# A change to a kernel

A Trainium2 kernel in raw Bass. Each change is traced through the code before it is run; then its result is given, and at the end why.

## The inputs

From the reference program:

~~~python
D_MODEL = 1024
BATCH = 1
SEQ = 256
DEPTH = 2
DEC_BATCH = 8
DEC_SEQ = 1
PAST_LEN = 2048
PAGE_SIZE = 128
MIX_DIM = 2 * D_MODEL
RWKV_DIM = MIX_DIM // 2
RWKV_HEAD = 64
RWKV_HEADS = RWKV_DIM // RWKV_HEAD
DECAY_LORA = 64
AAA_LORA = 64
GATE_LORA = 160
RWKV_PROJ = 3 * RWKV_DIM + DECAY_LORA + AAA_LORA + GATE_LORA
RWKV_GN_EPS = 64e-5
SC_DIM = MIX_DIM // 4
SC_WIDTH = 3
SC_PROJ = 3 * SC_DIM
SSM_DIM = MIX_DIM // 4
SSM_HEADDIM = 64
SSM_HEADS = SSM_DIM // SSM_HEADDIM
SSM_GROUPS = 2
SSM_STATE = 128
SSM_CONV = 4
SSM_CONV_DIM = SSM_DIM + 2 * SSM_GROUPS * SSM_STATE
SSM_PROJ = SSM_DIM + SSM_CONV_DIM + SSM_HEADS
SSD_CHUNK = 128
IN_COLS = RWKV_PROJ + SC_PROJ + SSM_PROJ
D_FF = 2816
NORM_EPS = 1e-6
kernel_name = 'hymba_rwkv7_shortconv_mamba2_macaron_step'
~~~

The reference program's inputs, by name, type and shape:

~~~text
x_prompt: float32 [1, 256, 1024]
x_sample: float32 [8, 1, 1024]
state_rwkv_shift: float32 [2, 8, 3360]
state_rwkv_wkv: float32 [2, 8, 16, 64, 64]
state_sc_buf: float32 [2, 8, 2, 512]
state_ssm_conv: float32 [2, 8, 3, 1024]
state_ssm: float32 [2, 8, 8, 64, 128]
norm_ffn1: float32 [2, 1024]
ffn1_w_in: float32 [2, 1024, 5632]
ffn1_w_out: float32 [2, 2816, 1024]
norm_mix: float32 [2, 1024]
w_in: float32 [2, 1024, 6440]
rwkv_mu: float32 [2, 3360]
rwkv_w0: float32 [2, 1024]
rwkv_w2: float32 [2, 64, 1024]
rwkv_a0: float32 [2, 1024]
rwkv_a2: float32 [2, 64, 1024]
rwkv_g2: float32 [2, 160, 1024]
rwkv_k_k: float32 [2, 1024]
rwkv_k_a: float32 [2, 1024]
rwkv_r_k: float32 [2, 16, 64]
rwkv_ln_w: float32 [2, 1024]
rwkv_ln_b: float32 [2, 1024]
sc_conv_w: float32 [2, 3, 512]
sc_norm: float32 [2, 512]
ssm_conv_w: float32 [2, 4, 1024]
ssm_conv_b: float32 [2, 1024]
ssm_dt_bias: float32 [2, 8]
ssm_A_log: float32 [2, 8]
ssm_D: float32 [2, 8]
ssm_norm: float32 [2, 512]
w_out: float32 [2, 2048, 1024]
norm_ffn2: float32 [2, 1024]
ffn2_w_in: float32 [2, 1024, 5632]
ffn2_w_out: float32 [2, 2816, 1024]
norm_final: float32 [1024]
~~~

## The kernel

This version passes the check below. Parts that the changes do not touch are left out, as marked.

~~~python
from contextlib import ExitStack
import numpy as np
import concourse.bass as bass
from concourse import mybir
F32 = mybir.dt.float32
F32R = mybir.dt.float32r
ALU = mybir.AluOpType
ACT = mybir.ActivationFunctionType
AX = mybir.AxisListType
P = 128
D = 1024
T = 256
NS = 8
N = T + NS
DEPTH = 2
KT = D // P
FF = 2816
FT = FF // P
HS = 64
RT = 8
# ... lines 21 to 28 left out
C = 64
NCH = T // C
# ... lines 31 to 37 left out
ROWS_B = (("sc_conv_w", 12), ("sc_norm", 4), ("ssm_conv_w", 32), ("ssm_conv_b", 8), ("ssm_norm", 4))
COL = {}
# ... lines 40 to 45 left out
def shape_constants():
    i = np.arange(P)
    same = (i[:, None] // C) == (i[None, :] // C)
    parts = {}
    parts["ident"] = np.eye(P)
# ... lines 51 to 61 stand in the diff
                                   np.where(i[None, :] >= i[:, None], 0.0, -1e30)], 1)
    one = np.zeros((P, 8, P))
    pair = np.zeros((P, 4, P))
    for h in range(8):
        one[h, h] = 1.0
        pair[h, h // 2, (h % 2) * HS:(h % 2 + 1) * HS] = 1.0
    parts["row8"] = one.reshape(P, -1)
    parts["pair8"] = pair.reshape(P, -1)
    parts["scan"] = np.tile((np.arange(C + 1) > 0) * 1.0, NCH)[None, :].repeat(P, 0)
    at, where = 0, {}
# ... lines 72 to 75 left out
CONST_WHERE = shape_constants()[1]
class Stage:
    def __init__(self, nc, tag):
        self.nc, self.tag, self.ctx, self.sems, self.named = nc, tag, ExitStack(), [], {}
    def __enter__(self):
        return self
    def sem(self, name):
        s = self.ctx.enter_context(self.nc.semaphore(f"{self.tag}_{name}"))
        self.sems.append(s)
        return s
    def s(self, name):
        if name not in self.named:
            self.named[name] = self.sem(name)
        return self.named[name]
    def sb(self, name, shape, dt=F32):
        return self.ctx.enter_context(self.nc.sbuf_tensor(f"{self.tag}_{name}", shape, dt))
# ... lines 92 to 99 left out
class Stream:
# ... lines 101 to 123 left out
        for (k, c0, w), src in self.pieces[p]:
# ... lines 125 to 143 left out
    def product(self, pe, n, out, x_hi, x_lo, start=True, stop=True):
        _, _, w, k = self.halves[n]
        pe.wait_ge(self.hi_ready, n + 1)
        pe.wait_ge(self.lo_ready[n % 2], n // 2 + 1)
        s = n % self.RING
        for j in range(k):
            pe.matmul(out, self.hi[:, s, j, 0:w], x_hi[:, j], start=start and j == 0, stop=False)
            pe.matmul(out, self.hi[:, s, j, 0:w], x_lo[:, j], start=False, stop=False)
            mm = pe.matmul(out, self.lo[:, s, j, 0:w], x_hi[:, j], start=False, stop=stop and j == k - 1)
        mm.then_inc(self.used, 1)
class Env:
    def const(self, name):
        at, n = CONST_WHERE[name]
        return self.cst[:, at:at + n]
# ... lines 158 to 198 left out
def ffn_stage(nc, env, layer, tag, gain, w_in, w_out):
    with Stage(nc, tag) as st:
        KP = FT // 2
# ... lines 202 to 214 left out
        ws = Stream(st, KP, pieces, halves)
# ... lines 216 to 222 left out
        IN = 2 * FT
        OUT = len(halves)
        with nc.Block() as block:
# ... lines 226 to 258 left out
            def _(dve):
# ... lines 260 to 281 left out
                for mt in range(KT):
                    c, off = mt // 2, mt % 2
# ... lines 284 to 291 left out
            def _(pe):
# ... lines 293 to 301 left out
                for n in range(IN, OUT):
                    c, kh, off = (n - IN) // 4, (n - IN) // 2 % 2, n % 2
                    mt = 2 * c + off
# ... lines 305 to 308 left out
def load_stage(nc, env, d):
    with Stage(nc, "load") as st:
        xp = st.sb("x_rows", [P, 2, D])
        xs = st.sb("x_sample_rows", [NS, D])
# ... lines 313 to 338 left out
def vector_stage(nc, env, layer, d):
    with Stage(nc, "vec") as st:
# ... lines 341 to 344 left out
        zeroed, landed = st.sem("rows_zeroed"), st.sem("rows_landed")
# ... lines 346 to 348 left out
        for which, group in ((0, ROWS_A), (1, ROWS_B)):
            for name, n in group:
                src = d[name][layer]
                at = COL[name] - which * P
                if name in ("rwkv_r_k", "sc_conv_w", "ssm_conv_w"):
                    src = src.rearrange("a b -> (a b)")
# ... lines 355 to 364 left out
        ps = env.ps
        nb = sum(n for _, n in ROWS_B)
# ... lines 367 to 420 left out
        ps = env.ps
# ... lines 422 to 469 left out
        pieces, halves, tiles = [], [], []
# ... lines 471 to 484 left out
        ws = Stream(st, KT, pieces, halves)
# ... lines 486 to 489 left out
        zeroed, prev_in, act_read = st.sem("zeroed"), st.sem("prev_in"), st.sem("act_read")
        last_in, shifted, mu_done = st.sem("last_in"), st.sem("shifted"), st.sem("shift_mu_done")
        H = len(halves)
        ps = env.ps
# ... lines 494 to 576 left out
def short_mixers_stage(nc, env, mix, layer, d):
    with Stage(nc, "ssm") as st:
        s, ps = st.s, env.ps
        ident, ones, mean = env.const("ident"), env.const("ones"), env.const("mean")
# ... lines 581 to 587 left out
        one_row, cum = st.sb("one_row", [8, T]), st.sb("cum", [8, T])
        das = st.sb("dt_sample", [8, 2 * NS])
        tok = st.sb("tok_cum_dt", [P, 4, 8])
# ... lines 591 to 605 left out
        with nc.Block() as block:
# ... lines 607 to 628 left out
            def _(pool):
# ... lines 630 to 633 left out
                for m in range(4):
                    dec = spread[:, m, 0:NS].unsqueeze(2).to_broadcast([P, NS, P])
                    pool.tensor_tensor(hst[:, m], hst[:, m], dec, ALU.mult).then_inc(s("hst_decayed"), 1)
            @block.scalar
            def _(act):
# ... lines 639 to 665 left out
                for g in range(2):
                    act.wait_ge(s("ssm_ms"), g + 1)
                    act.wait_ge(s("sc_inv"), 1)
                    act.activation(root[:, g], ps[:, 4 + g, 0:N], ACT.Sqrt, bias=env.eps[:, 0:1],
                                   scale=D / 256).then_inc(s("ssm_root"), 1)
# ... lines 671 to 694 left out
                dve.tensor_copy(tok[:], ps[:, 4, 0:32].rearrange("p (a h) -> p a h", a=4)).then_inc(s("tok_in"), 1)
# ... lines 696 to 818 left out
            def _(pe):
# ... lines 820 to 898 left out
                for q in range(7):
                    if q >= 4:
                        pe.wait_ge(s("shift_rows_done"), q - 3)
                    for i in range(4 * q, min(4 * q + 4, XT)):
                        mm = pe.transpose(ps[0:9, 4 + q % 4, (i % 4) * P:(i % 4 + 1) * P], mix.last[:, i], ident)
                    mm.then_inc(s("shift_ps"), 1)
# ... lines 905 to 913 stand in the diff
        x_added = st.sem("x_added")
        with nc.Block() as block:
            @block.sync
            def _(sp):
                for p in range(len(pieces)):
                    ws.load(sp, p)
            @block.gpsimd
            def _(pool):
                for n in range(0, len(halves), 2):
                    ws.split_lo(pool, n)
            @block.scalar
# ... lines 925 to 933 stand in the diff
                        ws.split_lo(dve, n + 1)
                        ws.split_lo(dve, n + 3)
                    dve.wait_ge(ws.used, n + 1)
                    dve.tensor_tensor(env.x[:, mt], env.ps[:, mt % 4, 0:N], env.x[:, mt], ALU.add).then_inc(x_added, 1)
# ... lines 938 to 949 stand in the diff
    mix = Mix()
    def make(ctx, name, shape, dt=F32):
        return ctx.enter_context(nc.sbuf_tensor(name, shape, dt))
    with ExitStack() as ctx:
        mix.xs = make(ctx, "xs", [P, XT, N])
        mix.last = make(ctx, "last_rows", [P, XT, 9])
        mix.ys_hi = make(ctx, "y_short_hi", [P, MT - RT, N], F32R)
        mix.ys_lo = make(ctx, "y_short_lo", [P, MT - RT, N], F32R)
        with ExitStack() as short:
            mix.sc = make(short, "sc_proj", [P, 12, N])
            mix.z = make(short, "z", [P, 4, N])
            mix.xbc = make(short, "xbc", [P, 8, 3 + N])
# ... lines 962 to 969 stand in the diff
    with ExitStack() as ctx:
        def make(name, shape, dt=F32):
            return ctx.enter_context(nc.sbuf_tensor(name, shape, dt))
        mix.kkn = make("kk_normed", [P, RT, N])
        mix.nb = make("minus_b", [P, RT, N])
        mix.cum = make("cum_decay", [P, RT, NCH, C + 1])
        mix.sws = make("decay_gate_sample", [P, RT, NS])
        mix.g = make("gate", [P, RT, N])
        mix.bonus = make("bonus", [P, RT, N])
# ... lines 979 to 981 left out
def rwkv_prepare(nc, env, mix, layer, d):
    with Stage(nc, "rprep") as st:
        s, ps = st.s, env.ps
# ... lines 985 to 992 left out
        with nc.Block() as block:
# ... lines 994 to 1000 left out
            def _(pool):
                pool.memset(gates[:, :, :, 0:1], 0.0).then_inc(s("gates_zero"), 1)
                pool.memset(lnb[:], 0.5 * float(np.log(LN_SCALE))).then_inc(s("ln_bias"), 1)
            @block.scalar
            def _(act):
                act.activation(mix.xs[0:64, 24], mix.xs[0:64, 24], ACT.Tanh).then_inc(s("lr_done"), 1)
                act.activation(mix.xs[:, 25], mix.xs[:, 25], ACT.Sigmoid).then_inc(s("lr_done"), 1)
                act.activation(mix.xs[0:32, 26], mix.xs[0:32, 26], ACT.Sigmoid).then_inc(s("lr_done"), 1)
                act.wait_ge(s("gates_zero"), 1)
                for p in range(RT):
                    w_ps, a_ps, g_ps = (ps[:, 2 * i + p % 2, 0:N] for i in range(3))
# ... lines 1012 to 1028 left out
            def _(pe):
                pe.wait_ge(s("lora_in"), 64)
                pe.wait_ge(s("lr_done"), 3)
                for p in range(RT):
                    w_ps, a_ps, g_ps = (ps[:, 2 * i + p % 2, 0:N] for i in range(3))
# ... lines 1034 to 1052 left out
            def _(dve):
# ... lines 1054 to 1059 left out
                for p in range(RT):
                    dve.tensor_tensor_scan(mix.cum[:, p].rearrange("p c t -> p (c t)"), env.const("scan"),
                                           gates[:, p].rearrange("p c t -> p (c t)"), 0.0, ALU.mult,
                                           ALU.add).then_inc(s("cum_done"), 1)
                dve.wait_ge(s("lora_read"), 3 * RT)
                for p in range(RT):
                    if p >= 2:
                        dve.wait_ge(s("k_done"), p - 1)
                    dve.tensor_scalar(fac[:, p % 2], mix.nb[:, p], env.col("rwkv_k_a", p), env.oka[:, p:p + 1],
                                      ALU.mult, ALU.add).then_inc(s("fac_done"), 1)
# ... lines 1070 to 1085 left out
                dve.tensor_tensor(mix.kkn[:], mix.kkn[:], nrm[:], ALU.mult).then_inc(s("kkn_done"), 1)
                dve.wait_ge(s("kkn_done"), 1)
                dve.scalar_tensor_tensor(out=mix.nb[:], in0=mix.kkn[:], scalar=-1.0, in1=mix.nb[:], op0=ALU.mult,
                                         op1=ALU.mult).then_inc(s("nb_done"), 1)
def rwkv_pairs(nc, env, mix, layer, d):
# ... lines 1091 to 1113 stand in the diff
                sp.wait_ge(s("fin_in"), 2 * RT)
                sp.dma_start(d["p_wkv"][layer, 0].rearrange("(m h) i j -> (h i) m j", h=2), fin[:]).then_inc(s("stored"), 16)
                sp.wait_ge(s("stored"), 16)
# ... lines 1117 to 1361 stand in the diff
        state = st.sb("sample_wkv", [P, RT, NS, HS])
        eye = st.sb("eye64", [P, HS])
        diag = st.sb("diag", [P, 2, NS, HS])
        prod, outer = st.sb("prod", [P, NS, HS]), st.sb("outer", [P, NS, HS])
        sav = st.sb("sample_sa", [P, RT, NS])
        wdec = st.sb("sample_decay", [P, RT, NS])
        dev, sq = st.sb("deviation", [P, RT, N]), st.sb("dev_sq", [P, RT, N])
        y, k, v = mix.xs[:, 0:8], mix.xs[:, 8:16], mix.xs[:, 16:24]
        ident, head = env.const("ident"), env.const("head")
# ... lines 1371 to 1373 left out
        with nc.Block() as block:
# ... lines 1375 to 1383 left out
            def _(act):
                act.activation(wdec[:], mix.sws[:], ACT.Exp, scale=-DECAY).then_inc(s("wdec_done"), 1)
                act.wait_ge(s("dev_done"), RT)
                act.activation(sq[:], dev[:], ACT.Square).then_inc(s("dev_sq"), 1)
                for m in range(RT):
                    act.wait_ge(s("var_ps"), m + 1)
# ... lines 1390 to 1398 stand in the diff
                    pe.wait_ge(s("diag_done"), n + 1)
                    if n >= 4:
                        pe.wait_ge(s("row_used"), n - 3)
                    pe.matmul(ps[:, n % 4, :], head, diag[:, n % 2].rearrange("p b j -> p (b j)"), start=True,
# ... lines 1403 to 1415 left out
            def _(dve):
                dve.tensor_tensor(eye[:], ident[:, 0:HS], ident[:, HS:P], ALU.add).then_inc(s("eye"), 1)
                dve.wait_ge(s("eye"), 1)
                dve.wait_ge(s("wdec_done"), 1)
                n = [0]
                def row_diag(vec):
# ... lines 1422 to 1424 left out
                    dve.tensor_tensor(diag[:, i % 2], eye[:].unsqueeze(1).to_broadcast([P, NS, HS]),
                                      vec.unsqueeze(2).to_broadcast([P, NS, HS]), ALU.mult).then_inc(s("diag_done"), 1)
# ... lines 1427 to 1434 left out
                for m in range(RT):
# ... lines 1436 to 1459 left out
                    dve.tensor_tensor(stt, stt, outer[:], ALU.add).then_inc(s("state_new"), 1)
# ... lines 1461 to 1466 left out
                for m in range(RT):
                    dve.wait_ge(s("mean_ps"), m + 1)
                    dve.scalar_tensor_tensor(out=dev[:, m], in0=ps[:, 4 + m % 4, 0:N], scalar=-1.0 / HS, in1=y[:, m],
                                             op0=ALU.mult, op1=ALU.add).then_inc(s("dev_done"), 1)
                dve.wait_ge(s("rstd"), 1)
                dve.tensor_tensor(dev[:], dev[:], sq[:], ALU.mult).then_inc(s("normed"), 1)
                dve.wait_ge(s("normed"), 1)
                for m in range(RT):
                    dve.tensor_scalar(dev[:, m], dev[:, m], env.col("rwkv_ln_w", m), env.col("rwkv_ln_b", m), ALU.mult,
                                      ALU.add).then_inc(s("affine"), 1)
# ... lines 1477 to 1486 stand in the diff
    "p_conv": (DEPTH, 1, 3, D), "p_ssm": (DEPTH, 1, 8, HS, P),
    "s_shift": (DEPTH, NS, RWKV_PROJ), "s_wkv": (DEPTH, NS, 16, HS, HS), "s_sc": (DEPTH, NS, 2, SC),
    "s_conv": (DEPTH, NS, 3, D), "s_ssm": (DEPTH, NS, 8, HS, P),
}
def trunk(nc, d, stages=("ffn1", "mix", "ffn2")):
    with ExitStack() as ctx:
        def sb(name, shape, dt=F32):
            return ctx.enter_context(nc.sbuf_tensor(name, shape, dt))
        env = Env()
        env.cst = sb("cst", [P, sum(n for _, n in CONST_WHERE.values())])
        env.x = sb("x", [P, KT, N])
        env.eps = sb("eps", [P, 3])
        env.cols = sb("cols", [P, NCOLS])
        env.omu = sb("one_minus_mu", [P, XT])
        env.oka = sb("one_minus_ka", [P, RT])
        env.shift = sb("shift_state", [P, XT, NS])
        env.scb = sb("sc_state", [P, ST, 2 * NS])
        env.conv = sb("conv_state", [P, 8, 3 * NS])
        env.heads = sb("ssm_heads", [8, 5])
        env.dcol = sb("ssm_d", [P, 4])
        env.ps = ctx.enter_context(nc.psum_tensor("ps", [P, 8, 512], F32))
# ... lines 1508 to 1534 left out
~~~

## The check

Each version is built for the chip and then run in the instruction-level simulator with its race detector on. The run must end, and the outputs must be finite and agree with the reference within bounds. A version can fail by a data race, a semaphore race, a deadlock, NaN or inf, wrong values, a read of memory that it has not written, or a refusal by the build. The simulator fills memory that was never written with NaN and refuses most reads of bytes that still belong to an earlier tile.

## Change 1, to the kernel above

~~~diff
--- before.py
+++ after.py
@@ -51,11 +51,12 @@
     parts["mean"] = np.full((P, P), 1.0 / D)
     parts["ones"] = np.ones((P, P))
     parts["head"] = same * 1.0
-    parts["cau"] = np.concatenate([same & (i[:, None] < i[None, :]), same & (i[:, None] <= i[None, :])], 1) * 1.0
-    parts["low"] = (same & (i[:, None] > i[None, :])) * 1.0
+    parts["cau2"] = np.concatenate([same & (i[:, None] < i[None, :]), same & (i[:, None] <= i[None, :])], 1) * 1.0
+    parts["eye64"] = np.concatenate([np.eye(C), np.eye(C)], 0)
     def level(b):
         return ((i[:, None] // (2 * b)) == (i[None, :] // (2 * b))) & (i[:, None] % (2 * b) >= b) & (i[None, :] % (2 * b) < b)
     parts["first"] = np.concatenate([level(1), level(1).T], 1) * 1.0
+    parts["first_compact"] = np.concatenate([level(1)[0:C, 0:C]] * 2, 0) * 1.0
     parts["levels"] = np.concatenate([level(b).T for b in LEVELS], 1) * 1.0
     t = np.arange(T)
     parts["neg"] = np.concatenate([np.where(t[None, :] >= i[:, None], 0.0, -1e30),
@@ -905,9 +906,12 @@
 def output_stage(nc, env, mix, layer, d):
     with Stage(nc, "out") as st:
         w = d["w_out"][layer].rearrange("(k p) c -> p k c", p=P)
+        yr_hi = st.sb("y_rwkv_hi", [P, RT, N], F32R)
+        yr_lo = st.sb("y_rwkv_lo", [P, RT, N], F32R)
+        y_hi_done, y_lo_done = st.sem("y_hi_done"), st.sem("y_lo_done")
         pieces, halves = [], []
         for c in range(KT // 2):
-            for kh in range(2):
+            for kh in (1, 0):
                 halves += [(len(pieces), off * P, P, KT) for off in range(2)]
                 pieces.append([((KT, 0, 2 * P), w[:, kh * KT:(kh + 1) * KT, c * 2 * P:(c + 1) * 2 * P])])
         ws = Stream(st, KT, pieces, halves)
@@ -925,9 +929,15 @@
             def _(act):
                 for n in range(len(halves)):
                     ws.split_hi(act, n)
+                    if n < 4:
+                        act.activation(yr_hi[:, 2 * n:2 * n + 2], mix.xs[:, 2 * n:2 * n + 2], ACT.Copy).then_inc(y_hi_done, 1)
             @block.vector
             def _(dve):
                 ws.split_lo(dve, 1)
+                for n in range(4):
+                    dve.wait_ge(y_hi_done, n + 1)
+                    dve.tensor_tensor(yr_lo[:, 2 * n:2 * n + 2], mix.xs[:, 2 * n:2 * n + 2],
+                                      yr_hi[:, 2 * n:2 * n + 2].bitcast(F32), ALU.subtract).then_inc(y_lo_done, 1)
                 for mt in range(KT):
                     n = 4 * (mt // 2) + 2 + mt % 2
                     if mt % 2 == 0:
@@ -938,12 +948,15 @@
             @block.tensor
             def _(pe):
                 for n in range(len(halves)):
-                    c, kh, off = n // 4, n // 2 % 2, n % 2
+                    c, second, off = n // 4, n // 2 % 2, n % 2
                     mt = 2 * c + off
-                    if mt >= 4 and kh == 0:
+                    if mt >= 4 and not second:
                         pe.wait_ge(x_added, mt - 3)
-                    ws.product(pe, n, env.ps[:, mt % 4, 0:N], (mix.yr_hi, mix.ys_hi)[kh], (mix.yr_lo, mix.ys_lo)[kh],
-                               start=kh == 0, stop=kh == 1)
+                    if n == 2:
+                        pe.wait_ge(y_hi_done, 4)
+                        pe.wait_ge(y_lo_done, 4)
+                    ws.product(pe, n, env.ps[:, mt % 4, 0:N], (mix.ys_hi, yr_hi)[second], (mix.ys_lo, yr_lo)[second],
+                               start=not second, stop=second == 1)
 class Mix:
     pass
 def mix_stages(nc, env, layer, d):
@@ -962,8 +975,6 @@
             mix.dt = make(short, "dt", [8, N])
             projection_stage(nc, env, mix, layer, d)
             short_mixers_stage(nc, env, mix, layer, d)
-        mix.yr_hi = make(ctx, "y_rwkv_hi", [P, RT, N], F32R)
-        mix.yr_lo = make(ctx, "y_rwkv_lo", [P, RT, N], F32R)
         rwkv_stage(nc, env, mix, layer, d)
         output_stage(nc, env, mix, layer, d)
 def rwkv_stage(nc, env, mix, layer, d):
@@ -1091,23 +1102,25 @@
     LV = len(LEVELS)
     with Stage(nc, "pair") as st:
         s, ps = st.s, env.ps
-        pq = st.sb("decays", [P, 3, 2, NCH, C + 1])
-        ar = st.sb("a_r", [P, 3, 2, T])
-        bk = st.sb("b_k", [P, 3, 2, T])
-        tok = st.sb("tok", [P, 2, 3, 2, P])
-        nbr = st.sb("n_br", [P, 2, 2, 2, 2, P])
-        akr = st.sb("ak_kr", [P, 2, 2, 2, 2, P])
-        low = st.sb("n_low", [P, 4, P])
-        lev = st.sb("n_levels", [P, 4, LV, P])
-        x = st.sb("inverse", [P, 2, 2, 4, P])
-        t1 = st.sb("n_x", [P, 4, P])
+        pq = st.sb("decays", [P, 4, 2, NCH, C + 1])
+        ar = st.sb("a_r", [P, 4, 2, T])
+        bk = st.sb("b_k", [P, 4, 2, T])
+        tok = st.sb("tok", [P, 3, 3, 2, P])
+        gm = st.sb("products", [P, 3, 4, 4, P])
+        lev = st.sb("n_levels", [P, LV, 4, P])
+        xc = st.sb("inverse", [P, 2, 2, 4, C])
+        xtb = st.sb("inverse_t", [P, 2, 4, P])
+        t1c, t1b = st.sb("n_x", [P, 4, C]), st.sb("n_x_block", [P, 4, P])
         rhs = st.sb("rhs", [P, P])
         sa = st.sb("sa", [P, 2, 2, P])
         s0 = st.sb("state", [P, P])
         fin = st.sb("final_state", [P, RT, C])
         r, k, v = mix.xs[:, 0:8], mix.xs[:, 8:16], mix.xs[:, 16:24]
-        ident, cau, lowm = env.const("ident"), env.const("cau"), env.const("low")
-        first, levels = env.const("first"), env.const("levels")
+        ident, cau = env.const("ident"), env.const("cau2")
+        first, levels, eye = env.const("first"), env.const("levels"), env.const("eye64")
+        firstc = env.const("first_compact")
+        half = (slice(0, C), slice(C, P))
+        T1B, UB, GB, CB, YB, TB, SB = 0, 1, 2, 4, 5, 6, 7
         with nc.Block() as block:
             @block.sync
             def _(sp):
@@ -1117,245 +1130,278 @@
             @block.gpsimd
             def _(pool):
                 def weigh(p):
-                    b3 = p % 3
+                    b4 = p % 4
                     pool.wait_ge(s("pq_done"), 2 * p + 2)
-                    if p >= 3:
-                        pool.wait_ge(s("y_ps"), p - 2)
+                    if p >= 4:
+                        pool.wait_ge(s("y_ps"), p - 3)
                     c4 = lambda a: a.rearrange("p (c t) -> p c t", c=NCH)
-                    dec, inv = pq[:, b3, 0], pq[:, b3, 1, :, 1:C + 1]
-                    for out, x0, x1 in ((ar[:, b3, 0], mix.kkn[:, p, 0:T], dec[:, :, 0:C]),
-                                        (bk[:, b3, 0], mix.nb[:, p, 0:T], inv),
-                                        (ar[:, b3, 1], r[:, p, 0:T], dec[:, :, 1:C + 1]),
-                                        (bk[:, b3, 1], k[:, p, 0:T], inv)):
+                    dec, inv = pq[:, b4, 0], pq[:, b4, 1, :, 1:C + 1]
+                    for out, x0, x1 in ((ar[:, b4, 0], mix.kkn[:, p, 0:T], dec[:, :, 0:C]),
+                                        (bk[:, b4, 0], mix.nb[:, p, 0:T], inv),
+                                        (ar[:, b4, 1], r[:, p, 0:T], dec[:, :, 1:C + 1]),
+                                        (bk[:, b4, 1], k[:, p, 0:T], inv)):
                         pool.tensor_tensor(c4(out), c4(x0), x1, ALU.mult).then_inc(s("weighed"), 1)
-                pool.memset(s0[:], 0.0).then_inc(s("s0_zero"), 1)
+                pool.memset(s0[:], 0.0).then_inc(s("zeroed"), 1)
+                pool.memset(t1b[:], 0.0).then_inc(s("zeroed"), 1)
                 weigh(0)
                 for p in range(RT):
-                    pool.wait_ge(s("masked"), 6 * p + 6)
-                    nt = nbr[:, p % 2, :, :, 0].rearrange("p q c t -> p (q c) t")
-                    if p >= 2:
-                        pool.wait_ge(s("sa_ps"), 4 * (p - 1))
-                    pool.tensor_tensor(x[:, p % 2, 0], low[:], first[:, 0:P].unsqueeze(1).to_broadcast([P, 4, P]),
-                                       ALU.mult).then_inc(s("first_done"), 1)
-                    pool.tensor_tensor(x[:, p % 2, 1], nt, first[:, P:2 * P].unsqueeze(1).to_broadcast([P, 4, P]),
-                                       ALU.mult).then_inc(s("first_done"), 1)
-                    if p:
-                        pool.wait_ge(s("t1_ps"), LV * p)
-                    for i in range(LV):
-                        pool.tensor_tensor(lev[:, :, i], nt, levels[:, i * P:(i + 1) * P].unsqueeze(1).to_broadcast([P, 4, P]),
-                                           ALU.mult).then_inc(s("lev_done"), 1)
                     if p + 1 < RT:
                         weigh(p + 1)
+                    pool.wait_ge(s("masked"), 4 * p + 4)
+                    nt = gm[:, p % 3, :, 0]
+                    def level(i):
+                        if p:
+                            pool.wait_ge(s("t1_ps"), LV * (p - 1) + i + 1)
+                        pool.tensor_tensor(lev[:, i], nt, levels[:, i * P:(i + 1) * P].unsqueeze(1).to_broadcast([P, 4, P]),
+                                           ALU.mult).then_inc(s("lev_done"), 1)
+                    level(0)
+                    pool.tensor_tensor(xtb[:, p % 2], nt, first[:, P:2 * P].unsqueeze(1).to_broadcast([P, 4, P]),
+                                       ALU.mult).then_inc(s("first_done"), 1)
+                    for i in range(1, LV):
+                        level(i)
             @block.scalar
             def _(act):
                 def decays(p):
-                    if p >= 3:
-                        act.wait_ge(s("st_in"), 8 * (p - 2))
-                        act.wait_ge(s("weighed"), 4 * (p - 2))
+                    if p >= 4:
+                        act.wait_ge(s("st_in"), 8 * (p - 3))
+                        act.wait_ge(s("weighed"), 4 * (p - 3))
                     for i, sign in enumerate((-DECAY, DECAY)):
-                        act.activation(pq[:, p % 3, i], mix.cum[:, p], ACT.Exp, scale=sign).then_inc(s("pq_done"), 1)
-                def tokens(p):
-                    act.wait_ge(s("tok_ps"), 2 * p + 1)
-                    if p >= 2:
-                        act.wait_ge(s("y_ps"), p - 1)
-                    act.activation(tok[:, p % 2, 0:2].rearrange("p a c f -> p (a c f)"), ps[:, 6, :],
-                                   ACT.Copy).then_inc(s("tok_in"), 1)
-                    act.wait_ge(s("tok_ps"), 2 * p + 2)
-                    act.activation(tok[:, p % 2, 2].rearrange("p c f -> p (c f)"), ps[:, 6, 0:T],
-                                   ACT.Copy).then_inc(s("tok_in"), 1)
+                        act.activation(pq[:, p % 4, i], mix.cum[:, p], ACT.Exp, scale=sign).then_inc(s("pq_done"), 1)
+                def tokens(p, part):
+                    act.wait_ge(s("tok_ps"), 2 * p + part + 1)
+                    dst, w = (tok[:, p % 3, 0:2], 512) if part == 0 else (tok[:, p % 3, 2:3], T)
+                    act.activation(dst.rearrange("p a c f -> p (a c f)"), ps[:, TB, 0:w], ACT.Copy).then_inc(s("tok_in"), 1)
                 def t1_copy(p, i):
                     n = LV * p + i
                     act.wait_ge(s("t1_ps"), n + 1)
                     if n:
                         act.wait_ge(s("u_ps"), n)
-                    act.activation(t1[:].rearrange("p q t -> p (q t)"), ps[:, 0, :], ACT.Copy).then_inc(s("t1_in"), 1)
+                    act.activation(t1c[:].rearrange("p q t -> p (q t)"), ps[:, T1B, 0:4 * C], ACT.Copy).then_inc(s("t1c_in"), 1)
                 def rhs_copy(p, c):
-                    w, n = slice(C * (c % 2), C * (c % 2) + C), 4 * p + c
+                    w, n = half[c % 2], 4 * p + c
                     act.wait_ge(s("rhs_ps"), n + 1)
-                    act.activation(rhs[w], ps[w, 3, 0:P], ACT.Copy).then_inc(s("rhs_in"), 1)
+                    act.activation(rhs[w], ps[w, SB, 0:P], ACT.Copy).then_inc(s("rhs_in"), 1)
                 def sa_copy(p, c):
-                    w, n = slice(C * (c % 2), C * (c % 2) + C), 4 * p + c
+                    w, n = half[c % 2], 4 * p + c
                     act.wait_ge(s("sa_ps"), n + 1)
-                    act.activation(sa[w, p % 2, c // 2], ps[w, 4, 0:P], ACT.Copy).then_inc(s("sa_in"), 1)
+                    act.activation(sa[w, p % 2, c // 2], ps[w, TB, 0:P], ACT.Copy).then_inc(s("sa_in"), 1)
                 def state_copy(p, c):
                     n = 4 * p + c
                     act.wait_ge(s("st_ps"), n + 1)
-                    act.wait_ge(s("s0_zero"), 1)
+                    act.wait_ge(s("zeroed"), 2)
                     if p and c == 0:
                         act.wait_ge(s("fin_ps"), p)
                     for h in range(2):
-                        q = slice(C * h, C * h + C)
-                        act.activation(s0[q, q], ps[q, 7, q], ACT.Copy,
-                                       scale=pq[q, p % 3, 0, c, C:C + 1]).then_inc(s("st_in"), 1)
+                        q = half[h]
+                        act.activation(s0[q, q], ps[q, SB, q], ACT.Copy,
+                                       scale=pq[q, p % 4, 0, c, C:C + 1]).then_inc(s("st_in"), 1)
                 def final_copy(p):
                     act.wait_ge(s("fin_ps"), p + 1)
                     for h in range(2):
-                        q = slice(C * h, C * h + C)
-                        act.activation(fin[q, p], ps[q, 7, q], ACT.Copy).then_inc(s("fin_in"), 1)
+                        q = half[h]
+                        act.activation(fin[q, p], ps[q, SB, q], ACT.Copy).then_inc(s("fin_in"), 1)
                 decays(0)
-                for p in range(RT + 1):
-                    if p < RT:
-                        tokens(p)
-                    if p + 1 < RT:
-                        decays(p + 1)
+                for g in range(RT + 2):
+                    l, c = g - 1, g - 2
                     for i in range(LV):
-                        if p < RT:
-                            t1_copy(p, i)
-                        if p and i:
-                            state_copy(p - 1, i - 1)
-                        if p and i < NCH:
-                            rhs_copy(p - 1, i)
-                            sa_copy(p - 1, i)
-                    if p:
-                        final_copy(p - 1)
+                        if 0 <= l < RT:
+                            t1_copy(l, i)
+                        if c >= 0 and i:
+                            state_copy(c, i - 1)
+                        if c >= 0 and i < NCH:
+                            rhs_copy(c, i)
+                        if g < RT and i < 2:
+                            tokens(g, i)
+                        if c >= 0 and i < NCH:
+                            sa_copy(c, i)
+                        if i == 1 and g + 1 < RT:
+                            decays(g + 1)
+                    if c >= 0:
+                        final_copy(c)
             @block.vector
             def _(dve):
-                for p in range(RT + 1):
-                    if p < RT:
-                        if p >= 2:
-                            dve.wait_ge(s("y_ps"), p - 1)
-                        if p:
-                            dve.wait_ge(s("first_done"), 2 * p)
-                        for q in range(2):
-                            dve.wait_ge(s("g_ps"), 2 * p + q + 1)
-                            two = lambda a: a.unsqueeze(1).to_broadcast([P, 2, 2 * P])
-                            for b, dst in ((0, nbr), (1, akr)):
-                                dve.tensor_tensor(dst[:, p % 2, q].rearrange("p c k t -> p c (k t)"),
-                                                  ps[:, b, :].rearrange("p (c t) -> p c t", c=2), two(cau),
-                                                  ALU.mult).then_inc(s("masked"), 1)
-                            dve.tensor_tensor(low[:, 2 * q:2 * q + 2], ps[:, 2, 0:2 * P].rearrange("p (c t) -> p c t", c=2),
-                                              lowm.unsqueeze(1).to_broadcast([P, 2, P]), ALU.mult).then_inc(s("masked"), 1)
-                        dve.wait_ge(s("first_done"), 2 * p + 2)
-                        xt = x[:, p % 2].rearrange("p a q t -> p (a q) t")
-                        dve.tensor_tensor(xt, xt, ident.unsqueeze(1).to_broadcast([P, 8, P]), ALU.add).then_inc(s("x_up"), 1)
-                        for i in range(LV):
-                            dve.wait_ge(s("x_up"), (LV + 1) * p + i + 1)
-                            dve.wait_ge(s("u_ps"), LV * p + i + 1)
-                            if i < LV - 1:
-                                dve.tensor_tensor(xt, xt, ps[:, 1:3, :].rearrange("p a (q t) -> p (a q) t", q=4),
-                                                  ALU.add).then_inc(s("x_up"), 1)
-                            else:
-                                dve.tensor_tensor(x[:, p % 2, 1], x[:, p % 2, 1],
-                                                  ps[:, 2, :].rearrange("p (q t) -> p q t", q=4), ALU.add).then_inc(s("x_up"), 1)
-                    if p:
-                        dve.wait_ge(s("y_ps"), p)
-                        dve.tensor_copy(r[:, p - 1, 0:T], ps[:, 5, 0:T]).then_inc(s("y_in"), 1)
+                def mask(p, j):
+                    dve.wait_ge(s("g_ps"), 4 * p + j + 1)
+                    if p >= 3 and j == 0:
+                        dve.wait_ge(s("y_ps"), p - 2)
+                    dve.tensor_tensor(gm[:, p % 3, j].rearrange("p (a k) t -> p a (k t)", a=2),
+                                      ps[:, GB + j % 2, :].rearrange("p (a t) -> p a t", a=2),
+                                      cau[:].unsqueeze(1).to_broadcast([P, 2, 2 * P]), ALU.mult).then_inc(s("masked"), 1)
+                def t1_block(p, i):
+                    n = LV * p + i
+                    dve.wait_ge(s("t1c_in"), n + 1)
+                    for w in half:
+                        dve.tensor_copy(t1b[w, :, w], t1c[w]).then_inc(s("t1b_in"), 1)
+                def update(p, i):
+                    n = LV * p + i
+                    dve.wait_ge(s("u_ps"), n + 1)
+                    dve.wait_ge(s("x_up"), n + p + 1)
+                    a = 0 if i < LV - 1 else 1
+                    dst = xc[:, p % 2, a:2].rearrange("p a q t -> p (a q t)")
+                    dve.tensor_tensor(dst, dst, ps[:, UB, a * T:2 * T], ALU.add).then_inc(s("x_up"), 1)
+                    if i < LV - 1:
+                        dve.wait_ge(s("x_up"), n + p + 2)
+                        for w in half:
+                            dve.tensor_copy(xtb[w, p % 2, :, w], xc[w, p % 2, 1]).then_inc(s("xtb_up"), 1)
+                def start(p):
+                    four = lambda a: a.unsqueeze(1).to_broadcast([P, 4, C])
+                    if p >= 2:
+                        dve.wait_ge(s("sa_ps"), 4 * (p - 1))
+                    dve.wait_ge(s("c_ps"), 2 * p + 2)
+                    dve.tensor_tensor(xc[:, p % 2, 0], ps[:, CB, 0:4 * C].rearrange("p (q t) -> p q t", q=4), four(firstc),
+                                      ALU.mult).then_inc(s("start"), 1)
+                    dve.wait_ge(s("first_done"), p + 1)
+                    dve.tensor_tensor(xtb[:, p % 2], xtb[:, p % 2], ident.unsqueeze(1).to_broadcast([P, 4, P]),
+                                      ALU.add).then_inc(s("start"), 1)
+                    dve.wait_ge(s("start"), 4 * p + 1)
+                    dve.tensor_tensor(xc[:, p % 2, 0], xc[:, p % 2, 0], four(eye), ALU.add).then_inc(s("x_up"), 1)
+                    dve.wait_ge(s("start"), 4 * p + 2)
+                    for w in half:
+                        dve.tensor_copy(xc[w, p % 2, 1], xtb[w, p % 2, :, w]).then_inc(s("start"), 1)
+                dve.wait_ge(s("zeroed"), 2)
+                for g in range(RT + 2):
+                    l, c = g - 1, g - 2
+                    for i in range(LV):
+                        if 0 <= l < RT:
+                            t1_block(l, i)
+                        if g < RT and i < 4:
+                            mask(g, i)
+                        if 0 <= l < RT:
+                            update(l, i)
+                    if g < RT:
+                        start(g)
+                    if c >= 0:
+                        dve.wait_ge(s("y_ps"), c + 1)
+                        dve.tensor_copy(r[:, c, 0:T], ps[:, YB, 0:T]).then_inc(s("y_in"), 1)
             @block.tensor
             def _(pe):
-                def turn(p):
-                    pe.wait_ge(s("weighed"), 4 * p + 4)
-                    if p:
-                        pe.wait_ge(s("tok_in"), 2 * p)
-                    for i in range(2):
+                def turn(p, part):
+                    if part == 0:
+                        pe.wait_ge(s("weighed"), 4 * p + 4)
+                    if p or part:
+                        pe.wait_ge(s("tok_in"), 2 * p + part)
+                    src = [bk[:, p % 4, 0], bk[:, p % 4, 1]] if part == 0 else [v[:, p]]
+                    for i, x0 in enumerate(src):
                         for cp in range(2):
-                            mm = pe.transpose(ps[:, 6, (2 * i + cp) * P:(2 * i + cp + 1) * P],
-                                              bk[:, p % 3, i, cp * P:(cp + 1) * P], ident)
+                            at = (2 * i + cp) * P
+                            mm = pe.transpose(ps[:, TB, at:at + P], x0[:, cp * P:(cp + 1) * P], ident)
                     mm.then_inc(s("tok_ps"), 1)
-                    pe.wait_ge(s("tok_in"), 2 * p + 1)
-                    for cp in range(2):
-                        mm = pe.transpose(ps[:, 6, cp * P:(cp + 1) * P], v[:, p, cp * P:(cp + 1) * P], ident)
-                    mm.then_inc(s("tok_ps"), 1)
-                def gram(p, q):
-                    h = slice(C * q, C * q + C)
-                    if q:
-                        pe.wait_ge(s("masked"), 6 * p + 3)
-                    elif p:
-                        pe.wait_ge(s("x_up"), (LV + 1) * p)
-                    for cp in range(2):
-                        c = slice(cp * P, cp * P + P)
-                        pe.matmul(ps[:, 0, cp * T:cp * T + T], bk[h, p % 3, 0, c], ar[h, p % 3, :, c], start=True, stop=True)
-                        pe.matmul(ps[:, 1, cp * T:cp * T + T], bk[h, p % 3, 1, c], ar[h, p % 3, :, c], start=True, stop=True)
-                        mm = pe.matmul(ps[:, 2, c], ar[h, p % 3, 0, c], bk[h, p % 3, 0, c], start=True, stop=True)
-                    mm.then_inc(s("g_ps"), 1)
+                def gram(p, j):
+                    h, cp, bank = half[j // 2], j % 2, GB + j % 2
+                    c, n = slice(cp * P, cp * P + P), 4 * p + j
+                    if n >= 2:
+                        pe.wait_ge(s("masked"), n - 1)
+                    if j == 0:
+                        pe.wait_ge(s("weighed"), 4 * p + 4)
+                        if p:
+                            pe.wait_ge(s("start"), 4 * p)
+                    pe.matmul(ps[:, bank, 0:T], bk[h, p % 4, 0, c], ar[h, p % 4, :, c], start=True, stop=True)
+                    pe.matmul(ps[:, bank, T:2 * T], bk[h, p % 4, 1, c], ar[h, p % 4, :, c], start=True,
+                              stop=True).then_inc(s("g_ps"), 1)
+                    if j == 2:
+                        pe.wait_ge(s("c_ps"), 2 * p + 1)
+                    for w in range(2):
+                        t = slice(cp * P + w * C, cp * P + w * C + C)
+                        mm = pe.matmul(ps[half[w], CB, j * C:j * C + C], ar[h, p % 4, 0, t], bk[h, p % 4, 0, t], start=True,
+                                       stop=True)
+                    if j % 2:
+                        mm.then_inc(s("c_ps"), 1)
                 def level_t1(p, i):
-                    pe.wait_ge(s("x_up"), (LV + 1) * p + i + 1)
-                    pe.wait_ge(s("lev_done"), LV * p + i + 1)
-                    if i == 0:
-                        pe.wait_ge(s("masked"), 6 * p + 6)
-                    else:
-                        pe.wait_ge(s("t1_in"), LV * p + i)
+                    n = LV * p + i
+                    pe.wait_ge(s("x_up"), n + p + 1)
+                    pe.wait_ge(s("lev_done"), n + 1)
+                    if n:
+                        pe.wait_ge(s("t1c_in"), n)
                     for q in range(4):
-                        mm = pe.matmul(ps[:, 0, q * P:(q + 1) * P], lev[:, q, i], x[:, p % 2, 0, q], start=True, stop=True)
+                        mm = pe.matmul(ps[:, T1B, q * C:(q + 1) * C], lev[:, i, q], xc[:, p % 2, 0, q], start=True, stop=True)
                     mm.then_inc(s("t1_ps"), 1)
                 def level_u(p, i):
-                    pe.wait_ge(s("t1_in"), LV * p + i + 1)
+                    n = LV * p + i
+                    pe.wait_ge(s("t1c_in"), n + 1)
+                    pe.wait_ge(s("x_up"), n + p + 1)
+                    if i == 0:
+                        pe.wait_ge(s("start"), 4 * p + 4)
+                    else:
+                        pe.wait_ge(s("xtb_up"), 2 * ((LV - 1) * p + i))
+                    if i < LV - 1:
+                        for q in range(4):
+                            pe.matmul(ps[:, UB, q * C:(q + 1) * C], xtb[:, p % 2, q], t1c[:, q], start=True, stop=True)
+                    pe.wait_ge(s("t1b_in"), 2 * n + 2)
                     for q in range(4):
-                        c = slice(q * P, (q + 1) * P)
-                        if i < LV - 1:
-                            pe.matmul(ps[:, 1, c], x[:, p % 2, 1, q], t1[:, q], start=True, stop=True)
-                        mm = pe.matmul(ps[:, 2, c], t1[:, q], x[:, p % 2, 1, q], start=True, stop=True)
+                        mm = pe.matmul(ps[:, UB, T + q * C:T + (q + 1) * C], t1b[:, q], xc[:, p % 2, 1, q], start=True, stop=True)
                     mm.then_inc(s("u_ps"), 1)
                 def chunk_rhs(p, c):
-                    cp, w, n = c // 2, slice(C * (c % 2), C * (c % 2) + C), 4 * p + c
+                    cp, w, n = c // 2, half[c % 2], 4 * p + c
                     if c == 0:
                         pe.wait_ge(s("x_up"), (LV + 1) * (p + 1))
                         pe.wait_ge(s("tok_in"), 2 * p + 2)
-                    if n:
-                        pe.wait_ge(s("rhs_in"), n)
+                        if p:
+                            pe.wait_ge(s("fin_in"), 2 * p)
+                    else:
+                        pe.wait_ge(s("st_in"), 2 * n)
                     for h in range(2):
-                        f = slice(C * h, C * h + C)
-                        mm = pe.matmul(ps[w, 3, f], akr[:, p % 2, h, cp, 0, w], tok[:, p % 2, 2, cp, f], start=h == 0,
+                        f = half[h]
+                        mm = pe.matmul(ps[w, SB, f], gm[:, p % 3, 2 * h + cp, 2, w], tok[:, p % 3, 2, cp, f], start=h == 0,
                                        stop=c == 0, skip_group_check=True)
                     if c:
-                        pe.wait_ge(s("st_in"), 2 * n)
-                        mm = pe.matmul(ps[w, 3, 0:P], ar[:, p % 3, 0, c * C:c * C + C], s0[:], start=False, stop=True,
+                        mm = pe.matmul(ps[w, SB, 0:P], ar[:, p % 4, 0, c * C:c * C + C], s0[:], start=False, stop=True,
                                        skip_group_check=True)
                     mm.then_inc(s("rhs_ps"), 1)
                     if c % 2 == 0:
                         if p and c == 0:
                             pe.wait_ge(s("y_in"), p)
                         for h in range(2):
-                            f = slice(C * h, C * h + C)
-                            pe.matmul(ps[f, 5, cp * P:cp * P + P], tok[:, p % 2, 2, cp, f], akr[:, p % 2, h, cp, 1],
+                            f = half[h]
+                            pe.matmul(ps[f, YB, cp * P:cp * P + P], tok[:, p % 3, 2, cp, f], gm[:, p % 3, 2 * h + cp, 3],
                                       start=c == 0, stop=False, skip_group_check=True)
                     if c:
-                        pe.matmul(ps[:, 5, c * C:c * C + C], s0[:], ar[:, p % 3, 1, c * C:c * C + C], start=False, stop=False,
+                        pe.matmul(ps[:, YB, c * C:c * C + C], s0[:], ar[:, p % 4, 1, c * C:c * C + C], start=False, stop=False,
                                   skip_group_check=True)
                 def chunk_sa(p, c):
-                    cp, w, n = c // 2, slice(C * (c % 2), C * (c % 2) + C), 4 * p + c
+                    cp, w, n = c // 2, half[c % 2], 4 * p + c
                     pe.wait_ge(s("rhs_in"), n + 1)
-                    if n:
-                        pe.wait_ge(s("sa_in"), n)
+                    pe.wait_ge(s("tok_in"), 2 * min(p + 3, RT) if c else min(2 * (p + 2) + 1, 2 * RT))
                     for h in range(2):
-                        f = slice(C * h, C * h + C)
-                        mm = pe.matmul(ps[w, 4, f], x[w, p % 2, 1, 2 * h + cp, w], rhs[w, f], start=True, stop=True)
+                        f = half[h]
+                        mm = pe.matmul(ps[w, TB, f], xc[w, p % 2, 1, 2 * h + cp], rhs[w, f], start=True, stop=True)
                     mm.then_inc(s("sa_ps"), 1)
                 def chunk_state(p, c):
-                    cp, w, n = c // 2, slice(C * (c % 2), C * (c % 2) + C), 4 * p + c
-                    if c == 0 and p:
-                        pe.wait_ge(s("fin_in"), 2 * p)
+                    cp, w, n = c // 2, half[c % 2], 4 * p + c
                     if c:
-                        pe.matmul(ps[:, 7, 0:P], ident, s0[:], start=True, stop=False)
-                    pe.matmul(ps[:, 7, 0:P], tok[w, p % 2, 1, cp], tok[w, p % 2, 2, cp], start=c == 0, stop=False)
+                        pe.matmul(ps[:, SB, 0:P], ident, s0[:], start=True, stop=False)
+                    pe.matmul(ps[:, SB, 0:P], tok[w, p % 3, 1, cp], tok[w, p % 3, 2, cp], start=c == 0, stop=False)
                     pe.wait_ge(s("sa_in"), n + 1)
-                    pe.matmul(ps[:, 7, 0:P], tok[w, p % 2, 0, cp], sa[w, p % 2, cp], start=False,
+                    pe.matmul(ps[:, SB, 0:P], tok[w, p % 3, 0, cp], sa[w, p % 2, cp], start=False,
                               stop=True).then_inc(s("st_ps"), 1)
                     if c % 2:
                         for h in range(2):
-                            f = slice(C * h, C * h + C)
-                            mm = pe.matmul(ps[f, 5, cp * P:cp * P + P], sa[:, p % 2, cp, f], nbr[:, p % 2, h, cp, 1],
+                            f = half[h]
+                            mm = pe.matmul(ps[f, YB, cp * P:cp * P + P], sa[:, p % 2, cp, f], gm[:, p % 3, 2 * h + cp, 1],
                                            start=False, stop=c == 3, skip_group_check=True)
                         if c == 3:
                             mm.then_inc(s("y_ps"), 1)
-                for p in range(RT + 1):
-                    if p < RT:
-                        turn(p)
-                        gram(p, 0)
-                        gram(p, 1)
+                for g in range(RT + 2):
+                    l, c = g - 1, g - 2
                     for i in range(LV):
-                        if p < RT:
-                            level_t1(p, i)
-                        if p and i:
-                            chunk_state(p - 1, i - 1)
-                        if p and i < NCH:
-                            chunk_rhs(p - 1, i)
-                        if p < RT:
-                            level_u(p, i)
-                        if p and i < NCH:
-                            chunk_sa(p - 1, i)
-                    if p:
-                        pe.wait_ge(s("st_in"), 8 * p)
-                        pe.transpose(ps[:, 7, 0:P], s0[:], ident).then_inc(s("fin_ps"), 1)
+                        if 0 <= l < RT:
+                            level_t1(l, i)
+                        if c >= 0 and i:
+                            chunk_state(c, i - 1)
+                        if c >= 0 and i < NCH:
+                            chunk_rhs(c, i)
+                        if g < RT and i < 2:
+                            turn(g, i)
+                        if g < RT and i == 0:
+                            gram(g, 0)
+                        if 0 <= l < RT:
+                            level_u(l, i)
+                        if c >= 0 and i < NCH:
+                            chunk_sa(c, i)
+                        if g < RT and i < 3:
+                            gram(g, i + 1)
+                    if c >= 0:
+                        pe.wait_ge(s("st_in"), 8 * (c + 1))
+                        pe.transpose(ps[:, SB, 0:P], s0[:], ident).then_inc(s("fin_ps"), 1)
 def rwkv_finish(nc, env, mix, layer, d):
     with Stage(nc, "rfin") as st:
         s, ps = st.s, env.ps
@@ -1390,9 +1436,6 @@
                     act.activation(sq[:, m], ps[:, m % 4, 0:N], ACT.Ln, bias=env.eps[:, 1:2], scale=1.0 / HS).then_inc(s("var_ln"), 1)
                 act.wait_ge(s("var_ln"), RT)
                 act.activation(sq[:], sq[:], ACT.Exp, scale=-0.5).then_inc(s("rstd"), 1)
-                for m in range(RT):
-                    act.wait_ge(s("y_out"), m + 1)
-                    act.activation(mix.yr_hi[:, m], dev[:, m], ACT.Copy).then_inc(s("y_hi"), 1)
             @block.tensor
             def _(pe):
                 for n in range(RT * V):
@@ -1477,10 +1520,7 @@
                 dve.wait_ge(s("affine"), RT)
                 step(dve.tensor_tensor(dev[:], dev[:], mix.bonus[:], ALU.add))
                 for m in range(RT):
-                    dve.tensor_tensor(dev[:, m], dev[:, m], mix.g[:, m], ALU.mult).then_inc(s("y_out"), 1)
-                for m in range(RT):
-                    dve.wait_ge(s("y_hi"), m + 1)
-                    dve.tensor_tensor(mix.yr_lo[:, m], dev[:, m], mix.yr_hi[:, m].bitcast(F32), ALU.subtract).then_inc(s("y_lo"), 1)
+                    dve.tensor_tensor(y[:, m], dev[:, m], mix.g[:, m], ALU.mult).then_inc(s("y_out"), 1)
 OUTS = {
     "y_prompt": (1, T, D), "y_sample": (NS, 1, D),
     "p_shift": (DEPTH, 1, RWKV_PROJ), "p_wkv": (DEPTH, 1, 16, HS, HS), "p_sc": (DEPTH, 1, 2, SC),
~~~

### Trace

1. Hunks in order.
- Constants: `cau` becomes `cau2`; `low` (128 columns) goes; `eye64` and `first_compact` (64 each) arrive, so `cst` keeps its width.
- `output_stage`: `yr_hi`/`yr_lo` become stage buffers filled by ACT and DVE; sems `y_hi_done`, `y_lo_done`; piece order (1, 0); operands swapped on PE.
- `mix_stages`: drops `mix.yr_hi`/`mix.yr_lo`.
- `rwkv_pairs`: a three-deep pipeline over g = 0..RT+1. Slots: pq/ar/bk 4, tok/gm 3, xc/xtb/sa 2, t1c/t1b 1. Banks: T1B 0, UB 1, GB 2-3, CB 4, YB 5, TB 6, SB 7.
- `rwkv_finish`: the `y_hi`/`y_lo` splits go; the result is written to `y[:, m]`.

2. Space, in bytes per partition. The replaced pair buffers were 6240+6144+6144+6144+8192+8192+2048+10240+8192+2048 = 63584. The new ones are 8320+8192+8192+9216+24576+10240+4096+4096+1024+2048 = 80000. Growth is 16416, and the two removed mix buffers give back 2·8·264·4 = 16896. The net is 480 bytes less. In the output stage the same 16896 only move. Space closes.

3. Shapes. Gram j writes 256+256 columns of one bank. `gm[:, slot, j]` viewed as [P,2,256] matches, and `cau2` is 256 wide. Index k is 0: b·a, 1: b·r, 2: k·a, 3: k·r. The readers use 2 for rhs, 3 and 1 for y, and 0 for `nt`, which matches the old nbr/akr halves. CB column j·64 on half w gets ar(t)·bk(s), the lower product of head j//2 and pair j%2. `firstc` keeps odd rows and even columns, as level(1) did.

4. Algebra of the compact form. `nt` is masked by `same`, so `lev` is block diagonal and lev.T @ xc0 is N_level·X in compact form. The first half of `level_u` is xtb.T @ t1c = X·T1; the second is t1b.T @ xc1 = T1ᵀ·Xᵀ. `update` adds 512 columns for i<4 and columns 256:512 for i=4. Off-diagonal blocks of t1b stay at the Pool memset zero, which DVE waits for with `zeroed` 2. Those of xtb are zero by mask and identity. It closes.

5. x_up counts, LV being 5 (`LEVELS` is left out; `first` handles 1, so 2..32 remain for C=64, and state index i-1 must reach 3). start(0) gives 1, update(0,0..4) gives 6, start(1) gives 7. `update` waits n+p+1 = 6p+i+1. `chunk_rhs(p,0)` waits 6(p+1), met at g=p+1. `start` adds 4 per p: waits 4p+1, 4p+2, 4p+4, and 4p from `gram`, all match. xtb_up adds 2 on four levels; level i waits 2(4p+i), which update(p,i-1) reaches.

6. Could ACT overwrite t1c while DVE still copies it into t1b? `t1_copy` waits `t1_ps` n+1 and `u_ps` n. But level_u(n-1) waits `t1b_in` 2n before its last matmuls, so `u_ps` n implies the DVE read is done. t1b itself is rewritten only after `t1c_in` n+1, which also follows `u_ps` n. Closed.

7. Bank 6 carries both tokens and sa. At g=5 (c=3): turn(5,0) follows chunk_state(3-1,3), which waited `sa_in` 12, so the last sa was read. chunk_sa(3,0) waits `tok_in` 11 = 2·5+1, and ACT does tokens(5,0) before sa_copy(3,0). turn(5,1) at i=1 follows chunk_state(3,0), which waited `sa_in` 13. chunk_sa(3,1) waits `tok_in` 12. At c=6 and 7 the minima cap at 16, and all 16 exist by then. Closed.

8. Bank 7 carries rhs, state and the final transpose. chunk_rhs(p,c) for c>0 waits `st_in` 2n, exactly the state copies before it; for c=0 it waits `fin_in` 2p. chunk_state follows chunk_sa, which waited `rhs_in` n+1. The transpose waits `st_in` 8(c+1). Within rhs, h=0 has start, clearing the bank's bits on the quadrants of w; h=1 then overwrites clear columns. The state group restarts with start=True. No accumulation group is interleaved. The Trainium skill's PSUM page describes this zero region. Closed.

9. Row tiles. The PSUM page says two TensorE writes from different row tiles of one tiling mode into one bank × quadrant collide. On GB, j=2 waits `masked` 4p+1, so bank 2 was already read. On CB, `if j == 2: pe.wait_ge(s("c_ps"), 2 * p + 1)` waits for j=1 to complete. The next p's j=0 waits `start` 4p. chunk_sa c=0 and c=1 use different rows but different quadrants, and later pairs are behind `sa_in`. Closed.

10. Ring slots. mask(p,0) waits `y_ps` p-2, meaning p-3 finished. weigh(p) waits `y_ps` p-3 for p-4. decays(p) waits `st_in` 8(p-3) and `weighed` 4(p-3). tokens(p) lost its y_ps wait, but final_copy(p-3) came earlier on ACT after `fin_ps`, whose transpose follows those y matmuls; the TensorE page states matmuls complete in program order. start(p) waits `sa_ps` 4(p-1), the last reader of that xc slot. Pool's xtb write follows t1_ps 5(p-1)+1, after level_u(p-2,4), and masked 4p+4, after DVE's copies of p-2. lev slot i waits t1_ps for its reader.

11. Deadlock. At g=0 Pool does weigh(0), then weigh(1) needs decays(1) from ACT at i=1, which needs turn(0,1); that needs `weighed` 4 and tok_in 1 only. At g=1 PE gram(1,0) waits `start` 4: start(0) needs c_ps 2, first_done 1, masked 4, all from g=0. In a middle trip gram(g,2) at i=1 needs mask(g,0), which DVE runs after t1_block(l,0) and before update(l,0); its gram(g,0) precedes level_u(l,0). gram(g,3) needs mask(g,1), behind gram(g,1) and update(l,0). start(g) needs `sa_ps` of c=g-2, reached at i=3 with nothing from start(g). At g=9 only the chunk work remains, with `y_in` 7 from g=8. No cycle.

12. YB: `chunk_rhs(p,0)` waits `y_in` p before start; its start clears the bank's bits for both column pairs. The DVE copy into r comes after `y_ps`, long after weigh(c) read r.

13. Output stage. Halves 4c, 4c+1 come from kh=1 and meet `ys`; 4c+2, 4c+3 meet `yr`. PE waits both y sems at n=2. y_hi_done 4 needs split_hi(3), for which products 0 and 1 are issued before the wait. DVE does split_lo(1) first, then the y parts. A ring of two or more suffices; its size and the split bodies are left out. All 8 tiles are covered by 2n:2n+2 for n<4. Old `n = 4*(mt//2)+2+mt%2` is still the finishing half.

14. Finish: y is read by the mean matmuls and DVE's dev lines before `y[:, m]` is rewritten; dev waited `mean_ps`. The output stage reads it in a later Block. Hidden waits on `y_hi`/`y_lo` are not visible.

15. Forecast: no fault found. The riskiest new access is ACT's rewrite of t1c beside DVE's read, closed by `pe.wait_ge(s("t1b_in"), 2 * n + 2)` before `u_ps`. Remaining doubt lies in the unseen Stream bodies. The version is expected to pass.

Verdict before the run: it passes the check (chance of passing: 86 in 100).

### Result

The version passed the check.

## Why change 1 passed

A near version failed with a data race:

~~~text
PsumBankConflict: PSUM bank conflict (core 0): PE WRITE(ps) and the earlier PE WRITE(ps) both use PSUM bank 4, partitions 0-31, and nothing orders them: the earlier instruction is PE instruction #3087 and engine PE is only synchronized with PE instructions through #3082. PSUM collision: two Tensor Engine matmuls from different row tiles (stationary operands at SBUF partitions 0 and 64, tiling mode 64x64) write the same PSUM bank quadrant (partitions 0-63 and 0-63) without ordering. The PE array runs different row tiles of one tiling mode concurrently; on trn2 this is NRT error 1004 (PSUM_COLLISION) at 4 or more fp32 columns per matmul and silently wrong sums at 1-2 columns.
[cut]
~~~

From that version to this one (the hunks that bear on the fault; 8 others are left out):

~~~diff
--- before.py
+++ after.py
@@ -1248,5 +1248,5 @@
                     if p >= 2:
                         dve.wait_ge(s("sa_ps"), 4 * (p - 1))
-                    dve.wait_ge(s("c_ps"), p + 1)
+                    dve.wait_ge(s("c_ps"), 2 * p + 2)
                     dve.tensor_tensor(xc[:, p % 2, 0], ps[:, CB, 0:4 * C].rearrange("p (q t) -> p q t", q=4), four(firstc),
                                       ALU.mult).then_inc(s("start"), 1)
@@ -1296,12 +1296,14 @@
                         if p:
                             pe.wait_ge(s("start"), 4 * p)
-                    pe.matmul(ps[:, bank, 0:T], bk[h, p % 3, 0, c], ar[h, p % 3, :, c], start=True, stop=True)
-                    pe.matmul(ps[:, bank, T:2 * T], bk[h, p % 3, 1, c], ar[h, p % 3, :, c], start=True,
+                    pe.matmul(ps[:, bank, 0:T], bk[h, p % 4, 0, c], ar[h, p % 4, :, c], start=True, stop=True)
+                    pe.matmul(ps[:, bank, T:2 * T], bk[h, p % 4, 1, c], ar[h, p % 4, :, c], start=True,
                               stop=True).then_inc(s("g_ps"), 1)
+                    if j == 2:
+                        pe.wait_ge(s("c_ps"), 2 * p + 1)
                     for w in range(2):
                         t = slice(cp * P + w * C, cp * P + w * C + C)
-                        mm = pe.matmul(ps[half[w], CB, j * C:j * C + C], ar[h, p % 3, 0, t], bk[h, p % 3, 0, t], start=True,
+                        mm = pe.matmul(ps[half[w], CB, j * C:j * C + C], ar[h, p % 4, 0, t], bk[h, p % 4, 0, t], start=True,
                                        stop=True)
-                    if j == 3:
+                    if j % 2:
                         mm.then_inc(s("c_ps"), 1)
                 def level_t1(p, i):
~~~

The fragile place is bank CB (4). `gram` j=0,1 writes it from SBUF partitions 0-63 and j=2,3 from 64-127, both to partitions 0-63 and 64-127. The rule comes from the message and the Trainium skill's PSUM page: TensorE writes from different row tiles of one tiling mode may not share a bank and quadrant unordered.

The earlier waits do not cover this. At j=2, `pe.wait_ge(s("masked"), n - 1)` asks for 4p+1. The mask behind that count waited for `g_ps` 4p+1, which is carried by a GB matmul issued before j=0's CB matmuls, so that count proves neither j=0's nor j=1's CB writes complete. In the printed loop the gap is open at p=0, where no `level_u` runs; for p>=1, `level_u(p-1,1)` before j=2 waits `t1c_in`, a count behind a T1 matmul issued after j=1. The near version raised `c_ps` only under `if j == 3:`, and its run reported a conflict in bank 4 between stationary operands at partitions 0 and 64, PE being synchronized only through #3082 while the earlier write was #3087. In `rwkv_pairs` only `gram` writes bank 4, and `start` 4p orders one p's writes before the next's, so the pair is a CB write of j=0 or 1 against one of the second head (j=2 or 3).

The passing version raises `c_ps` under `if j % 2:` and adds `pe.wait_ge(s("c_ps"), 2 * p + 1)` at j=2. That count is met only when j=1's last CB matmul completes. DVE's wait is recounted to `2 * p + 2`, so it still covers j=3, and `start` 4p orders the next p's j=0 behind that read.

The trace in hindsight. The forecast was right. Step 9 decided it: it quotes the `c_ps` wait and names the row-tile rule. The bytes (63584, 80000, 480 less), `x_up` 6p+i+1, `tok_in` 11 and 12, and `start` 4 per p recount correctly. Step 15 ranked the t1c rewrite as riskiest, while the near run broke at CB, which step 9 had already closed. Step 5 inferred LV although `LEVELS` is left out, step 13 assumed the ring size and split bodies, and step 14 could not see waits on `y_hi` and `y_lo`. The pass settles those doubts for the simulator; nothing was run on a chip.

To carry over. When small-K matmuls of one tiling mode from different partition halves write one PSUM bank and quadrant, find a completion wait that covers the last write of the first half, or an explicit drain between them. A count carried by an earlier matmul of the same call does not cover it.
